# A change to a kernel

A Trainium2 kernel in raw Bass. Each change is traced through the code before it is run; then its result is given, and at the end why.

## The inputs

From the reference program:

~~~python
D_MODEL = 1024
BATCH = 1
SEQ = 256
DEPTH = 1
POOL_WINDOWS = (2, 4, 8, 16)
POOL_GROUPS = 4
POOL_CH = D_MODEL // 8
POOL_WIDTH = POOL_GROUPS * POOL_CH
CONV_WIDTH = D_MODEL // 2
CONV_K = 31
SGU_CHUNK = 128
SGU_HEADS = 4
SGU_HEAD_DIM = D_MODEL // 8
SGU_WIDTH = SGU_HEADS * SGU_HEAD_DIM
N_BRANCH = 3
BRANCH_WIDTH = 512
IN_WIDTH = POOL_WIDTH + 2 * CONV_WIDTH + 2 * SGU_WIDTH + N_BRANCH * D_MODEL
N_EXPERTS = 32
TOP_K = 4
D_FF = D_MODEL
SWIGLU_LIMIT = 7.0
SWIGLU_ALPHA = 1.702
MOE_BLOCK = 256
PLE_DIM = 256
EPS = 1e-6
kernel_name = "hybrid_pool_conv_sgu_moe_block"
_drawn_inputs = setup_inputs
def setup_inputs(seed: int = 0) -> dict:
    key = jax.random.key(seed)
    ks = iter(jax.random.split(key, 40))
    f32 = jnp.float32
    L, D = DEPTH, D_MODEL
    def nrm(shape, scale):
        return jax.random.normal(next(ks), shape, f32) * scale
    def gain(shape):
        return 1.0 + nrm(shape, 0.05)
    return {
        "x": nrm((BATCH, SEQ, D), 1.0),
        "p": nrm((L, BATCH, SEQ, PLE_DIM), 1.0),
        "mix_norm": gain((L, D)),
        "w_in": nrm((L, D, IN_WIDTH), D ** -0.5),
        "b_in": nrm((L, IN_WIDTH), 0.02),
        "pool_w": nrm((L, POOL_GROUPS, POOL_CH, POOL_CH), POOL_CH ** -0.5),
        "pool_scale": gain((L, POOL_WIDTH)),
        "conv_w": nrm((L, CONV_K, CONV_WIDTH), CONV_K ** -0.5),
        "conv_b": nrm((L, CONV_WIDTH), 0.02),
        "conv_norm_g": gain((L, CONV_WIDTH)),
        "conv_norm_b": nrm((L, CONV_WIDTH), 0.02),
        "sgu_norm_g": gain((L, SGU_WIDTH)),
        "sgu_norm_b": nrm((L, SGU_WIDTH), 0.02),
        "sgu_w": nrm((L, SGU_HEADS, SGU_CHUNK, SGU_CHUNK), 0.5 * SGU_CHUNK ** -0.5),
        "sgu_b": gain((L, SGU_HEADS, SGU_CHUNK)),
        "branch_w": nrm((L, N_BRANCH, BRANCH_WIDTH, D), BRANCH_WIDTH ** -0.5),
        "branch_b": nrm((L, N_BRANCH, D), 0.02),
        "w_out": nrm((L, D, D), D ** -0.5),
        "moe_norm": gain((L, D)),
        "router_w": nrm((L, D, N_EXPERTS), D ** -0.5),
        "router_b": nrm((L, N_EXPERTS), 0.01),
        "expert_w_up": nrm((L, N_EXPERTS, D, 2 * D_FF), D ** -0.5),
        "expert_b_up": nrm((L, N_EXPERTS, 2 * D_FF), 0.02),
        "expert_w_down": nrm((L, N_EXPERTS, D_FF, D), D_FF ** -0.5),
        "expert_b_down": nrm((L, N_EXPERTS, D), 0.02),
        "ple_norm": gain((L, D)),
        "ple_gate_w": nrm((L, D, D), D ** -0.5),
        "ple_proj_w": nrm((L, PLE_DIM, D), PLE_DIM ** -0.5),
        "final_norm": gain((D,)),
    }
def setup_inputs(seed=0):
    import zlib
    import numpy as np
    out = dict(_drawn_inputs(seed))
    spreads = {}
    factors = {'sgu_norm_b': 6.997,
     'expert_b_up': 6.664,
     'expert_b_down': 7.608,
     'ple_norm': 7.828,
     'conv_norm_b': 3.404,
     'sgu_norm_g': 3.917,
     'router_b': 3.415}
    for name, (base, spread) in spreads.items():
        noise = np.random.default_rng([zlib.crc32(name.encode()), seed]).standard_normal(out[name].shape)
        drawn = base * np.exp(spread * noise) if base else spread * noise
        out[name] = __import__('jax').numpy.asarray(drawn.astype(out[name].dtype))
    for name, factor in factors.items():
        out[name] = (out[name] * factor).astype(out[name].dtype)
    return out
~~~

## The kernel

This version passes the check below. Parts that the changes do not touch are left out, as marked.

~~~python
import math
from contextlib import ExitStack
import concourse.bass as bass
from concourse import mybir
F32 = mybir.dt.float32
F32R = mybir.dt.float32r
BF16 = mybir.dt.bfloat16
I32 = mybir.dt.int32
U32 = mybir.dt.uint32
ALU = mybir.AluOpType
ACT = mybir.ActivationFunctionType
AX = mybir.AxisListType.X
P = 128
T = 256
TT = T // P
D = 1024
KT = D // P
CH = 512
CT = CH // P
CONV_K = 31
POOL_PAD = 16
N_EXP = 32
TOP_K = 4
SLOTS = 64
ROUNDS = T // SLOTS
N_BRANCH = 3
BIAS_PARTS = 3
PLE = 256
EPS = 1e-6
LIMIT = 7.0
ALPHA = 1.702
SIG_MAX = 1.0 / (1.0 + math.exp(-ALPHA * LIMIT))
UNIT = 2048
UP_SLOTS, DOWN_SLOTS = 16, 4
BIG = 2 * UNIT
UP_ROWS, DOWN_ROWS = BIG // (2 * D), BIG // D
UP_UNITS, DOWN_UNITS = KT // UP_ROWS, KT // DOWN_ROWS
# ... lines 38 to 50 left out
POOL_BR, CONV_BR, SGU_BR = range(N_BRANCH)
# ... lines 52 to 60 left out
def mix_slot(unit):
    return unit % MIX_SLOTS, unit // MIX_SLOTS + (unit % MIX_SLOTS > 0)
# ... lines 63 to 71 stand in the diff
POOL_SUMS_UNIT, POOLED_UNIT, V_STATS_UNIT, V_NORM_UNIT = 7, 8, 10, 13
SGU_MATMUL_UNIT = 15
YA_UNIT = 19
BIAS_UNIT, SGU_UNIT = 16, 9
EARLY_EXPERT = 2
AHEAD = N_EXP - 4
def build(nc, x, p, mix_norm, w_in, b_in, pool_w, pool_scale, conv_w, conv_b, conv_norm_g,
# ... lines 79 to 81 left out
    with ExitStack() as ctx:
        def sb(name, shape, dt=F32):
            return ctx.enter_context(nc.sbuf_tensor(name, shape, dt))
        def sem(name):
            return ctx.enter_context(nc.semaphore(name))
# ... lines 87 to 90 left out
        xs = sb("xs", [P, TT, D])
# ... lines 92 to 108 left out
        extra = sb("extra", [P, 768])
        pick_bias = sb("pick_bias", [P, SLOTS], BF16)
        ident = sb("ident", [P, P])
# ... lines 112 to 118 left out
        before = sb("before", [P, P], BF16)
        slot_ids = sb("slot_ids", [P, 2, SLOTS])
        prm = sb("prm", [P, N_ROWS])
        pool_mix = sb("pool_mix", [P, CT, P])
        pT = sb("pT", [P, PLE // P, T])
        rb = sb("rb", [P, N_EXP])
        QPAD = ROUNDS * N_EXP + 2
        pos = sb("pos", [P, TT, QPAD])
        gate_w = sb("gate_w", [P, TT, QPAD])
# ... lines 128 to 183 left out
        ya_lo = nc.alloc_sbuf_tensor_at("ya_lo", [P, CT, T], F32R, offset=temp_at + 5856 * 4)
        yb_lo = nc.alloc_sbuf_tensor_at("yb_lo", [P, CT, T], F32R, offset=xs_at)
        yc_lo = nc.alloc_sbuf_tensor_at("yc_lo", [P, CT, T], F32R, offset=xs_at + D * 4)
        sig_gate = pooled
        RANKED = N_EXP + TOP_K
        logits = extra[:, 0:72].rearrange("p (a e) -> p a e", a=TT)
        marked = extra[:, 72:144].rearrange("p (a e) -> p a e", a=TT)
        shares = extra[:, 144:208].rearrange("p (a e) -> p a e", a=TT)
# ... lines 192 to 198 stand in the diff
        weightT = extra[:, 512:768].rearrange("p (a t) -> p a t", a=TT)
        sig = work[:, 2048:2560]
        glu = sig
# ... lines 202 to 207 left out
        act_cols = glu.rearrange("p (c r) -> p c r", r=DOWN_ROWS)
        act_rows = glu.rearrange("p (c r) -> p r c", r=DOWN_ROWS)
        up_units = up_ring[:, :, :].rearrange("p (s a) b -> p s (a b)", a=2)
        down_units = down_ring[:, :, :].rearrange("p (s a) b -> p s (a b)", a=2)
        hT_flat = hT[:, :, :].rearrange("p a b -> p (a b)")
        xe = hT_flat[:, 0:1024].rearrange("p (b m g s) -> p b m g s", b=2, m=4, g=2)
        rT = hT_flat.rearrange("p (a k t) -> p a k t", a=TT, k=KT)
# ... lines 215 to 221 stand in the diff
        final_out = up_ring[:, 9:10, :].rearrange("p a (b c) -> p (a b) c", b=TT)
        final_gain = work[:, 0:1024]
# ... lines 224 to 230 stand in the diff
            return ps[:, 1, P * (k - 6):P * (k - 5)]
        def quarter(bank, n=4):
            return ps[:, bank:bank + 2, :].rearrange("p a (b t) -> p (a b) t", t=T)[:, 0:n, :]
# ... lines 234 to 241 left out
        bdown_loaded = sem("bdown_loaded")
# ... lines 243 to 247 left out
        mix_loaded = [sem(f"mix_loaded{s}") for s in range(MIX_SLOTS)]
        up_loaded = [sem(f"up_loaded{s}") for s in range(2 * UP_UNITS)]
# ... lines 250 to 255 stand in the diff
        down_used = sem("down_used")
        consts_ready = sem("consts_ready")
# ... lines 258 to 276 left out
        act_half_ready = sem("act_half_ready")
# ... lines 278 to 327 left out
        logits_done = sem("logits_done")
# ... lines 329 to 331 left out
        pos_done = sem("pos_done")
        totals_done = sem("totals_done")
# ... lines 334 to 341 stand in the diff
        picked_ready = sem("picked_ready")
        pickedT_done = sem("pickedT_done")
        xe_ready = sem("xe_ready")
# ... lines 345 to 348 left out
        up_done = sem("up_done")
        lin_ready = sem("lin_ready")
        sig_ready = sem("sig_ready")
        prod_ready = sem("prod_ready")
# ... lines 353 to 355 left out
        y_ready = sem("y_ready")
        comb_done = sem("comb_done")
# ... lines 358 to 381 left out
        def gathered(q):
            if isinstance(q, int) and AHEAD + 2 <= q < N_EXP:
                return AHEAD + 2 if q == N_EXP - 1 else q + 1
            return q
        def xe_of(q, b):
            return last_xe if isinstance(q, int) and q == N_EXP - 1 else xe[:, b]
        def wait_past(eng, semaphore, value):
            if isinstance(value, int) and value <= 0:
# ... lines 390 to 396 stand in the diff
            if unit > LATE_HI_UNIT and unit % HI_BUFS == HI_BUFS - 1:
                return late_hi[:, :]
# ... lines 399 to 408 left out
        def _(sp):
            for a in range(TT):
                sp.dma_start(x_sb[:, a, :], x[0, a * P:(a + 1) * P, :]).then_inc(x_loaded[a], 16)
            def mix_source(u):
                if u < BRANCH_UNIT0:
                    col = CHUNKS[u // 2][1]
                    rows = (u % 2) * 512
# ... lines 416 to 430 left out
            for name, _ in PARAMS[4:]:
                rows = rows128(mixer_small[name])
                at = ROW[name] - EARLY_ROWS
# ... lines 434 to 443 stand in the diff
                sp.dma_start(up_units[:, first:first + 2, :].rearrange("p s b -> p (s b)"), rows[:, h, :]
                             ).then_inc(up_loaded[first], 16)
            def load_down(c, e):
                rows = expert_w_down[0, bass.ds(e, 1)].rearrange("a (p c r) n -> p (a c) (r n)", p=P, r=DOWN_ROWS)
                sp.dma_start(down_units[:, c, :], rows[:, c, :]).then_inc(down_loaded[c], 16)
# ... lines 449 to 475 left out
            rows = expert_w_up[0, 0].rearrange("(h p r) n -> p h r n", p=P, r=2 * UP_ROWS)
            for r in range(UP_ROWS):
                landed = single_rows_loaded if r == 0 else up_loaded[2]
                sp.wait_ge(w_used, OUT_UNIT0 + 1 + r)
                sp.dma_start(up_ring[:, RAW_SLOT + r, :], rows[:, 1, r, :]).then_inc(landed, 16)
# ... lines 481 to 486 left out
            def refill_up(q, j, e, units=range(UP_UNITS)):
                for c in units:
                    sp.wait_ge(up_used, UP_UNITS * (q - 2) + c + 1)
                    load_up(j, c, e)
            def refill_up_pairs(q, j, e, halves=range(2)):
                for h in halves:
                    sp.wait_ge(up_used, UP_UNITS * (q - 2) + 2 * h + 2)
                    load_up_pair(j, h, e)
            def refill_down(q, e, units=range(DOWN_UNITS)):
                for c in units:
                    sp.wait_ge(down_used, DOWN_UNITS * (q - 1) + c + 1)
                    load_down(c, e)
            def load_last_rows(j, e):
                c = UP_UNITS - 1
                rows = expert_w_up[0, e].rearrange("(h p k r) n -> p h k r n", p=P, k=2, r=UP_ROWS)
                for r in range(UP_ROWS):
                    landed = single_rows_loaded if r == 0 else up_loaded[UP_UNITS * j + c]
                    sp.dma_start(up_ring[:, 2 * (UP_UNITS * j + c) + r, :], rows[:, 1, 1, r, :]).then_inc(landed, 16)
# ... lines 505 to 509 left out
            def load_last_halves(e):
                c, n = DOWN_UNITS - 1, UNIT
                rows = expert_w_down[0, e].rearrange("(p c r) n -> p c (r n)", p=P, r=DOWN_ROWS)
                for half in range(2):
                    landed = last_half_loaded if half == 0 else down_loaded[c]
# ... lines 515 to 530 stand in the diff
            e = EARLY_LOADS
            refill_up_pairs(e, 0, e)
            refill_down(e - 1, e - 1)
            for q in range(e, e + 5):
                refill_up_pairs(q + 1, (q + 1) % 2, q + 1, [0])
# ... lines 536 to 546 stand in the diff
            refill_up(e, 0, e)
            refill_down(e, e)
            refill_up(e + 1, 1, e + 1, range(UP_UNITS - 1))
            sp.wait_ge(up_used, UP_UNITS * e)
            load_last_rows(1, e + 1)
            refill_down(e + 1, e + 1, range(DOWN_UNITS - 1))
            sp.wait_ge(down_used, DOWN_UNITS * (e + 1))
            load_last_halves(e + 1)
            sp.wait_ge(flag_ready, 1)
# ... lines 556 to 558 left out
            with sp.If(overflow > 0):
# ... lines 560 to 565 left out
                sp.wait_ge(up_used, UP_UNITS * ROUNDS * N_EXP)
# ... lines 567 to 574 left out
        def _(pool):
            nc.gpsimd.memset(ident[:, :], 0.0).then_inc(pool_order, 1)
# ... lines 577 to 604 left out
            pool.dma_start(pool_mix[:, :, :], pool_w[0].rearrange("g c d -> c g d")).then_inc(mats_loaded, 16)
# ... lines 606 to 622 left out
        def _(act):
# ... lines 624 to 637 left out
            for name, _ in PARAMS[:4]:
                rows = rows128(mixer_small[name])
# ... lines 640 to 647 left out
            def split(u):
                slot, turn = mix_slot(u)
# ... lines 650 to 663 left out
            def round_rest(part):
                rows = slice(N_EXP * part, N_EXP * (part + 1))
                return nc.scalar.activation(b_parts[rows, :], b_rest[rows, :], ACT.Copy)
            def round_biases(step):
                rows = slice(0, BIAS_PARTS * N_EXP)
# ... lines 669 to 681 left out
            for n, (name, col) in enumerate(CHUNKS):
# ... lines 683 to 719 left out
                if n == 6:
# ... lines 721 to 727 left out
                    nc.scalar.activation(ya_hi[:, :, :], yaT[:, :, :], ACT.Copy).then_inc(ya_hi_ready, 1)
# ... lines 729 to 732 left out
            nc.scalar.activation(yc_hi[:, :, :], uT[:, :, :], ACT.Copy).then_inc(yc_hi_ready, 1)
            split(BRANCH_UNIT0 + 3)
            act.wait_ge(var_done, 1)
            nc.scalar.activation(conv_rstd, ps[:, 5, 0:T], ACT.Sqrt, bias=eps).then_inc(conv_rms_ready, 1)
# ... lines 737 to 744 left out
            nc.scalar.activation(yb_hi[:, :, :], convT[:, :, :], ACT.Copy).then_inc(yb_hi_ready, 1)
            def round_merged(half):
                act.wait_ge(merged_ready, half + 1)
                nc.scalar.activation(m_hi[half][:, :, :], hT[:, 4 * half:4 * half + 4, :], ACT.Copy
# ... lines 749 to 752 left out
            split(BRANCH_UNIT0 + 7)
            round_merged(1)
# ... lines 755 to 761 stand in the diff
                                     ps[:, 2 * a + half, 0:256 * pairs], ACT.Copy).then_inc(rt_act, 1)
            act.wait_ge(x_ready, 1)
# ... lines 764 to 773 left out
            act.wait_ge(routT_done, 4)
            router_columns(1, 1, pairs=1)
# ... lines 776 to 783 stand in the diff
            act.wait_ge(top_ready, 1)
            nc.scalar.activation(shares[:, :, :], shares[:, :, :], ACT.Exp).then_inc(top_exp, 1)
# ... lines 786 to 799 stand in the diff
                act.wait_ge(down_used, DOWN_UNITS * (q + 1))
                nc.scalar.activation(y_sb, ps[:, Y, :], ACT.Copy).then_inc(y_ready, 1)
# ... lines 802 to 813 stand in the diff
                if not (isinstance(q, int) and q == N_EXP - 2):
                    copy_picked(q + 1)
                act.wait_ge(actT_done, q + 1)
                wait_past(act, down_used, DOWN_UNITS * q)
                nc.scalar.activation(actT[:, :, :, :].rearrange("p m g s -> p (m g s)"), ps[:, ACTT, :],
# ... lines 819 to 824 stand in the diff
                act.wait_ge(up_done, q + 1)
                act.wait_ge(prod_ready, 2 * q)
                nc.scalar.activation(sig, ps[:, GLU, :], ACT.Sigmoid, scale=ALPHA).then_inc(sig_ready, 1)
                act.wait_ge(down_used, DOWN_UNITS * q)
# ... lines 829 to 852 stand in the diff
                nc.scalar.activation(ple_sig[:, a, at:at + n], ps[:, FINAL_BANK[i], at % 512:at % 512 + n],
                                     ACT.Sigmoid, scale=rstd[:, a:a + 1]).then_inc(ple_sig_ready, 1)
            def tile_squares(i):
                a, at, n = FINAL[i]
                act.wait_ge(ple_x_ready, i + 1)
                own(nc.scalar.activation(xs[:, a, at:at + n], x_sb[:, a, at:at + n], ACT.Square,
# ... lines 859 to 910 left out
        def _(dve):
            steps = [0]
            def own(ins):
                steps[0] += 1
                ins.then_inc(dve_order, 1)
# ... lines 916 to 964 left out
            def bias_rest(step):
                rows = slice(0 if step == 0 else 2 * N_EXP, BIAS_PARTS * N_EXP)
# ... lines 967 to 1071 left out
            def gate_branch(i):
                br, half = BRANCH_ORDER[i]
                first, final = br == POOL_BR, br == CONV_BR
# ... lines 1075 to 1232 left out
            last.then_inc(gates_ready, 1)
            dve.wait_ge(gates_ready, 1)
            def scale_xe(q, b):
                dve.wait_ge(pickedT_done, gathered(q) + 2)
                nc.vector.tensor_tensor(xe_of(q, b), ps[:, GATHER, :].rearrange("p (m g s) -> p m g s", m=4, g=2),
                                        moe_gain_of(0, 4), ALU.mult).then_inc(xe_ready, 1)
            dve.wait_ge(totals_done, 1)
            own(nc.vector.reduce_max(most, ps[:, TOTALS, 0:N_EXP], AX))
            nc.vector.tensor_scalar(flag[:, 0:1], most, float(SLOTS), None, ALU.is_gt).then_inc(flag_ready, 1)
# ... lines 1242 to 1251 left out
            def expert_weights(q, e):
                wait_past(dve, up_done, q)
# ... lines 1254 to 1256 left out
            def gated_product(q):
                dve.wait_ge(up_done, q + 1)
                nc.vector.tensor_scalar(lin, ps[:, LIN, :], 1.0 + LIMIT, 1.0 - LIMIT, ALU.min, ALU.max
                                        ).then_inc(lin_ready, 1)
                dve.wait_ge(lin_ready, q + 1)
                dve.wait_ge(sig_ready, q + 1)
                nc.vector.scalar_tensor_tensor(out=lin, in0=ps[:, GLU, :], scalar=LIMIT, in1=lin, op0=ALU.min,
                                               op1=ALU.mult).then_inc(prod_ready, 1)
                dve.wait_ge(prod_ready, 2 * q + 1)
            def expert(q, e, j):
                expert_weights(q, e)
                ahead = isinstance(q, int) and q == AHEAD
                skip = isinstance(q, int) and q == N_EXP - 2
                if not skip:
                    dve.wait_ge(gather_done, q + (3 if isinstance(q, int) and q == AHEAD + 1 else 2))
                    half[0] = 1 - j
                    make_select(q + 1)
                gated_product(q)
                nc.vector.scalar_tensor_tensor(out=glu, in0=sig, scalar=SIG_MAX, in1=lin, op0=ALU.min,
                                               op1=ALU.mult).then_inc(prod_ready, 1)
                if ahead:
                    half[0] = j
                    make_select(N_EXP - 1)
                if not skip:
                    scale_xe(q + 1, 1 - j)
                if ahead:
# ... lines 1283 to 1297 stand in the diff
            overflow = dve.value_load(flag[0:1, 0:1], min_val=0, max_val=1)
            with dve.Fori(1, AHEAD // 2) as i:
                for j in range(2):
                    expert(2 * i + j, 2 * i + j, j)
            for q in range(AHEAD, N_EXP - 2):
                expert(q, q, q % 2)
            expert(N_EXP - 2, N_EXP - 2, 0)
            def finish(q):
                for h in range(2):
                    cols = slice(512 * h, 512 * (h + 1))
                    if h == 0:
                        dve.wait_ge(comb_done, comb_before(q) + 1)
                    nc.vector.tensor_tensor(x_sb[:, 0, cols], x_sb[:, 0, cols], ps[:, SUMS + h, :],
                                            ALU.add).then_inc(x_final, 1)
                for k in range(KT):
                    gain = ROW["ple_norm"] + k
                    if k % 4 == 0:
                        dve.wait_ge(xfT_done, k // 4 + 1)
                    nc.vector.tensor_scalar(h_hi[:, k, 0:P], final_columns(0, k), prm[:, gain:gain + 1], None,
                                            ALU.mult).then_inc(xf_hi_ready[0], 1)
                dve.wait_ge(comb_done, comb_before(q) + 2)
                nc.vector.tensor_tensor(x_sb[:, 1, :], x_sb[:, 1, :],
                                        ps[:, SUMS + 2:SUMS + 4, :].rearrange("p a b -> p (a b)"),
                                        ALU.add).then_inc(x_final, 1)
            def final_low_parts(a):
                for k in range(KT):
                    gain = ROW["ple_norm"] + k
                    dve.wait_ge(xf_hi_ready[a], k + 1)
                    nc.vector.scalar_tensor_tensor(
                        out=h_lo[:, k, P * a:P * (a + 1)], in0=final_columns(a, k),
                        scalar=prm[:, gain:gain + 1], in1=h_hi[:, k, P * a:P * (a + 1)].bitcast(F32),
                        op0=ALU.mult, op1=ALU.subtract).then_inc(xf_lo_ready, 1)
# ... lines 1330 to 1348 left out
            def final_norm_of(a):
# ... lines 1350 to 1352 left out
                for h in range(2):
                    cols = slice(h * 512, (h + 1) * 512)
                    nc.vector.tensor_scalar(final_out[:, a, cols], final_out[:, a, cols], frstd[:, a:a + 1], None,
                                            ALU.mult).then_inc(final_ready, 1)
# ... lines 1357 to 1393 left out
        def _(pe):
# ... lines 1395 to 1603 left out
            def router_sum(a):
                pe.wait_ge(partial_ready, a + 1)
                nc.tensor.matmul(ps[:, 6 + a, 0:N_EXP], partial[:, a * P:(a + 1) * P], fold[:, :], start=True,
                                 stop=True).then_inc(logits_done, 1)
# ... lines 1608 to 1635 left out
            def gather(q, b):
                pe.wait_ge(select_ready, gathered(q) + 1)
                pe.wait_ge(xe_ready, gathered(q) + 1)
# ... lines 1639 to 1643 left out
            def picked_to_columns(q):
                pe.wait_ge(picked_ready, gathered(q) + 1)
# ... lines 1646 to 1658 left out
            for c in range(2):
                for a in range(TT):
                    for g in range(2):
                        last = nc.tensor.matmul(ps[64 * g:64 * g + 64, FIRST[c], 0:256], select[:, 0, a, :],
                                                x_pairs[:, a, g, :, c, :], start=(a == 0), stop=(a == TT - 1))
                last.then_inc(gather_done, 1)
            first_to_columns(0)
# ... lines 1666 to 1694 stand in the diff
                        pe.wait_ge(single_rows_loaded, 32)
                    if by_row:
# ... lines 1697 to 1699 left out
                    elif j + c == 0 and not first:
                        pe.wait_ge(up_loaded[0], 16 * turn)
                    elif c % 2 == 0:
                        pe.wait_ge(up_loaded[UP_UNITS * j + c], 16 * turn + 16)
                    elif not joined(q, JOINED_UP):
                        pe.wait_ge(up_loaded[UP_UNITS * j + c], 16 * single_loads(q, 2, JOINED_UP))
                    for r in range(UP_ROWS):
                        k = UP_ROWS * c + r
                        if by_row and r == 1:
                            pe.wait_ge(up_loaded[UP_UNITS * j + c], 16 * single_loads(q, 2, JOINED_UP))
# ... lines 1710 to 1712 left out
                        for side in range(2):
                            for g in range(2):
                                ins = nc.tensor.matmul(ps[64 * g:64 * g + 64, GLU + side, :],
# ... lines 1716 to 1718 left out
                    ins.then_inc(up_used, 1)
                pe.wait_ge(pick_ready, q + 1)
                if first:
                    pe.wait_ge(fills_ready, 2)
                    pe.wait_ge(b_parts_ready, 1)
                for side in range(2):
                    for g in range(2):
                        ins = nc.tensor.matmul(ps[64 * g:64 * g + 64, GLU + side, :], pick_bias[:, :],
# ... lines 1727 to 1735 stand in the diff
            def act_columns(q):
                pe.wait_ge(prod_ready, 2 * q + 2)
                for m in range(4):
                    last = nc.tensor.transpose(ps[:, ACTT, m * P:(m + 1) * P], act_rows[:, m, :], ident[:, :])
                last.then_inc(actT_done, 1)
            def down(q, c, last=False):
                pe.wait_ge(actT_ready, q + 1)
                wait_past(pe, y_ready, q)
                if last and c == DOWN_UNITS - 1:
                    pe.wait_ge(last_half_loaded, 16)
                pe.wait_ge(down_loaded[c], 16 * q + 16)
                for r in range(DOWN_ROWS):
                    for g in range(2):
                        last = nc.tensor.matmul(ps[64 * g:64 * g + 64, Y, :], actT[:, r, c, :],
# ... lines 1750 to 1789 stand in the diff
                if not (isinstance(q, int) and q == N_EXP - 2):
                    picked_to_columns(q + 1)
# ... lines 1792 to 1816 stand in the diff
                    if by_half:
                        pe.wait_ge(last_half_loaded, 16)
                    else:
                        pe.wait_ge(down_loaded[c], 16 * q + 16)
                    for r in range(DOWN_ROWS):
                        if by_half and r == DOWN_ROWS // 2:
# ... lines 1823 to 1825 left out
                        for g in range(2):
                            ins = nc.tensor.matmul(ps[64 * g:64 * g + 64, Y, :], actT[:, r, c, :],
# ... lines 1828 to 1849 stand in the diff
                for k in range(first, last):
                    ins = nc.tensor.transpose(final_columns(a, k), x_sb[:, a, k * P:(k + 1) * P], ident[:, :])
                ins.then_inc(xfT_done, 1)
# ... lines 1853 to 1872 left out
            def last_stage():
# ... lines 1874 to 1884 left out
                for i in range(2, 5):
                    for w, h in ((g_hi, h_hi), (g_hi, h_lo), (g_lo, h_hi)):
# ... lines 1887 to 1893 stand in the diff
                with pe.Fori(N_EXP // 2, ROUNDS * N_EXP // 2) as i:
                    for j in range(2):
                        expert(2 * i + j, j, i)
                finish(ROUNDS * N_EXP - 1)
# ... lines 1898 to 1916 left out
~~~

## The check

Each version is built for the chip and then run in the instruction-level simulator with its race detector on. The run must end, and the outputs must be finite and agree with the reference within bounds. A version can fail by a data race, a semaphore race, a deadlock, NaN or inf, wrong values, a read of memory that it has not written, or a refusal by the build. The simulator fills memory that was never written with NaN and refuses most reads of bytes that still belong to an earlier tile. The race detector takes semaphore waits and drains, with what follows from them, as order. Queue order serves between TensorE's matmuls and transposes, except in the row-tile case below; on another engine it does not order a compute instruction's write after an earlier compute instruction's read, whatever the distance. It also counts as data races, when nothing orders them, two engines on one PSUM bank and 32-partition quadrant, reads included; two matmuls from different row tiles of one tiling mode into one bank and quadrant; and two Pool instructions in which different Q7 cores both read or both write the same 16 partitions, the cores being counted from each operand's start partition. A wait on an engine's compute instruction covers its earlier compute instructions. Most reads of SBUF or PSUM bytes last written under another tensor's name are refused, padding included.

## Change 1, to the kernel above

~~~diff
--- before.py
+++ after.py
@@ -63,9 +63,10 @@
 FINAL = [(0, 0, 512), (0, 512, 512), (1, 0, 512), (1, 512, 256), (1, 768, 256)]
 FINAL_BANK = [4, 5, 6, 7, 0]
 EARLY_LOADS = 16
-JOINED_UP = range(5, N_EXP - 6)
-UNROLLED = 6
-PROJ_FIRST, PROJ_PARTS = 10, 4
+JOINED_UP = range(4, N_EXP - 4)
+PROJ_PARTS = 4
+PAIRS = len(JOINED_UP) // 2 // PROJ_PARTS
+assert JOINED_UP.start + 2 * PAIRS * PROJ_PARTS == JOINED_UP.stop
 CONV_UNIT = 5
 TAPS_AFTER = {5: 2, 6: 2, 8: 1, 9: 2, 11: 2, 12: 2, 14: 2, 15: 2, 16: 2, 17: 2, 18: 3, 19: 2, 20: 3, 21: 3}
 assert sum(TAPS_AFTER.values()) == CONV_K - 1
@@ -192,7 +193,8 @@
         chosen = extra[:, 208:240].bitcast(BF16).rearrange("p (a e) -> p a e", a=TT)
         pos0 = extra[:, 240:304].rearrange("p (a e) -> p a e", a=TT)
         top = extra[:, 304:320].rearrange("p (a e) -> p a e", a=TT)
-        gateT = extra[0:N_EXP, 512:768]
+        gateT = xs[:, 0, 0:T]
+        b_down = xs[:, 1, 0:512]
         squared = work[:, 2048:2560].bitcast(BF16)
         partial = work[:, 2816:3072]
         lin = extra[:, 0:512]
@@ -215,7 +217,6 @@
         last_xe = xs[:, 0, 512:1024].rearrange("p (m g s) -> p m g s", m=4, g=2)
         actT = hT_flat[:, 1024:1536].rearrange("p (m g s) -> p m g s", m=4, g=2)
         y_sb = hT_flat[:, 1536:2048]
-        b_down = [pool_mix[0:N_EXP, :, :].rearrange("p a b -> p (a b)"), y_sb[0:N_EXP, :]]
         ple_w = b_rest[:, :].rearrange("p (c n) -> p c n", c=2)
         ple_proj = b_rest[:, :].rearrange("p (a n) -> p a n", a=TT)
         ple_sig = up_ring[:, 8:9, :].rearrange("p a (b c) -> p (a b) c", b=TT)
@@ -224,7 +225,7 @@
         ps = ctx.enter_context(nc.psum_tensor("ps", [P, 8, 512], F32))
         GLU, LIN, GATHER, Y, SUMS = 0, 1, 2, 3, 4
         ACTT, WT = GLU, LIN
-        FIRST, POS, TOTALS, GATE_T = (GATHER, Y), 4, 6, Y
+        FIRST, POS, TOTALS = (GATHER, Y), 4, 6
         def final_columns(a, k):
             return ps[:, 2 * a + k // 4, P * (k % 4):P * (k % 4 + 1)]
         def last_columns(k):
@@ -250,6 +251,7 @@
         down_loaded = [sem(f"down_loaded{s}") for s in range(DOWN_UNITS)]
         single_rows_loaded = sem("single_rows_loaded")
         early_row_loaded = sem("early_row_loaded")
+        early_unit_loaded = sem("early_unit_loaded")
         last_half_loaded = sem("last_half_loaded")
         w_used = sem("w_used")
         up_used = sem("up_used")
@@ -334,8 +336,6 @@
         gates_ready = sem("gates_ready")
         gateT_done = sem("gateT_done")
         gateT_ready = sem("gateT_ready")
-        bdown_done = sem("bdown_done")
-        bdown_added = sem("bdown_added")
         flag_ready = sem("flag_ready")
         select_ready = sem("select_ready")
         gather_done = sem("gather_done")
@@ -390,7 +390,7 @@
                 return
             eng.wait_ge(semaphore, value)
         def comb_before(q):
-            return TT * (q + 1)
+            return TT * q
         def raw_unit(unit):
             return up_ring[:, RAW_SLOT + mix_slot(unit)[0], :]
         def hi_unit(unit):
@@ -434,10 +434,10 @@
                 sp.dma_start(late_rows[at:at + rows.shape[0], :], rows).then_inc(late_rows_loaded, 16)
             sp.dma_start(tap_rows[0:CONV_K * CT, :], conv_w[0].rearrange("k (c n) -> (k c) n", n=P)
                           ).then_inc(late_rows_loaded, 16)
-            def load_up(j, c, e):
+            def load_up(j, c, e, landed=None):
+                landed = up_loaded[UP_UNITS * j + c] if landed is None else landed
                 rows = expert_w_up[0, bass.ds(e, 1)].rearrange("a (h p k r) n -> p (a h) k (r n)", p=P, k=2, r=UP_ROWS)
-                sp.dma_start(up_units[:, UP_UNITS * j + c, :], rows[:, c // 2, c % 2, :]
-                             ).then_inc(up_loaded[UP_UNITS * j + c], 16)
+                sp.dma_start(up_units[:, UP_UNITS * j + c, :], rows[:, c // 2, c % 2, :]).then_inc(landed, 16)
             def load_up_pair(j, h, e):
                 first = UP_UNITS * j + 2 * h
                 rows = expert_w_up[0, bass.ds(e, 1)].rearrange("a (h p r) n -> p (a h) (r n)", p=P, r=2 * UP_ROWS)
@@ -515,16 +515,19 @@
                     sp.dma_start(down_ring[:, 2 * c + half, :], rows[:, c, n * half:n * (half + 1)]
                                  ).then_inc(landed, 16)
             sp.wait_ge(up_used, 1)
-            load_up(0, 0, EARLY_EXPERT + 2)
+            e = JOINED_UP.start
+            load_up(0, 0, e, early_unit_loaded)
             refill_up(EARLY_EXPERT, 0, EARLY_EXPERT, range(1, UP_UNITS))
             refill_down(1, 1)
             refill_up(3, 1, 3)
             refill_down(2, 2)
-            refill_up(EARLY_EXPERT + 2, 0, EARLY_EXPERT + 2, range(1, UP_UNITS))
-            refill_down(3, 3)
-            refill_up_pairs(5, 1, 5)
-            refill_down(4, 4)
-            with sp.Fori(UNROLLED // 2, EARLY_LOADS // 2) as i:
+            sp.wait_ge(up_used, UP_UNITS * (e - 2) + 2)
+            load_up(0, 1, e, up_loaded[0])
+            refill_up_pairs(e, 0, e, [1])
+            refill_down(e - 1, e - 1)
+            refill_up_pairs(e + 1, 1, e + 1)
+            refill_down(e, e)
+            with sp.Fori(e // 2 + 1, EARLY_LOADS // 2) as i:
                 for j in range(2):
                     refill_up_pairs(2 * i + j, j, 2 * i + j)
                     refill_down(2 * i + j - 1, 2 * i + j - 1)
@@ -536,11 +539,11 @@
                 refill_down(q, q)
                 refill_up_pairs(q + 1, (q + 1) % 2, q + 1, [1])
             refill_down(e + 5, e + 5)
-            with sp.Fori(EARLY_LOADS // 2 + 3, N_EXP // 2 - 3) as i:
+            with sp.Fori(EARLY_LOADS // 2 + 3, JOINED_UP.stop // 2) as i:
                 for j in range(2):
                     refill_up_pairs(2 * i + j, j, 2 * i + j)
                     refill_down(2 * i + j, 2 * i + j)
-            for q in range(N_EXP - 6, N_EXP - 2):
+            for q in range(JOINED_UP.stop, N_EXP - 2):
                 refill_up(q, q % 2, q)
                 refill_down(q, q)
             e = N_EXP - 2
@@ -755,7 +758,6 @@
             split(BRANCH_UNIT0 + 8)
             split(BRANCH_UNIT0 + 9)
             nc.scalar.activation(small[:, 34:35], eps, ACT.Sqrt)
-            act.dma_start(b_down[0], expert_b_down[0, :, 0:512]).then_inc(bdown_loaded, 16)
             def router_columns(a, half, pairs=2):
                 k = 4 * half
                 nc.scalar.activation(rT[:, a, k:k + 2 * pairs, :].rearrange("p k t -> p (k t)"),
@@ -776,8 +778,6 @@
             act.wait_ge(half_ssq_ready, 1)
             nc.scalar.activation(rms[:, 1:2], half_ssq[:, 1:2], ACT.Sqrt, bias=half_mean, scale=1.0 / D
                                  ).then_inc(rms_ready, 1)
-            act.wait_ge(logits_done, 2)
-            act.dma_start(b_down[1], expert_b_down[0, :, 512:1024]).then_inc(bdown_loaded, 16)
             def copy_picked(q):
                 act.wait_ge(gather_done, gathered(q) + 2)
                 nc.scalar.activation(picked[:, :], ps[:, GATHER, :], ACT.Copy).then_inc(picked_ready, 1)
@@ -786,14 +786,12 @@
             act.wait_ge(gather_done, 2)
             nc.scalar.activation(picked[:, 256:512], ps[:, FIRST[1], 0:256], ACT.Copy).then_inc(first_copied, 1)
             nc.scalar.activation(small[:, 34:35], eps, ACT.Sigmoid)
-            act.wait_ge(gateT_done, 1)
-            nc.scalar.activation(gateT, ps[0:N_EXP, GATE_T, 0:T], ACT.Copy).then_inc(gateT_ready, 1)
             def split_gate(m):
                 act.wait_ge(ple_gate_loaded[m], 16)
                 nc.scalar.activation(g_hi[:, m, :], up_ring[:, m, :], ACT.Copy).then_inc(g_hi_ready, 1)
             def copy_weights(q):
                 act.wait_ge(weightT_done, q + 1)
-                act.wait_ge(comb_done, comb_before(q))
+                wait_past(act, comb_done, comb_before(q))
                 nc.scalar.activation(weightT[:, :, :].rearrange("p a t -> p (a t)"), ps[:, WT, 0:2 * P],
                                      ACT.Copy).then_inc(weightT_ready, 1)
             def copy_y(q):
@@ -802,12 +800,10 @@
             def copy_projection(part):
                 n = D // PROJ_PARTS
                 act.wait_ge(ple_proj_done, part + 1)
-                nc.scalar.activation(ple_proj[:, :, n * part:n * (part + 1)],
+                nc.scalar.activation(ple_proj[:, :, bass.ds(part * n, n)],
                                      ps[:, GATHER, :].rearrange("p (a n) -> p a n", a=TT), ACT.Copy
                                      ).then_inc(ple_proj_ready, 1)
-            def expert(q, part=None):
-                if part is not None:
-                    copy_projection(part)
+            def expert(q):
                 act.wait_ge(up_done, q + 1)
                 wait_past(act, prod_ready, 2 * q)
                 nc.scalar.activation(sig, ps[:, GLU, :], ACT.Sigmoid, scale=ALPHA).then_inc(sig_ready, 1)
@@ -819,6 +815,9 @@
                                      ACT.Copy).then_inc(actT_ready, 1)
                 if isinstance(q, int) and q == AHEAD:
                     copy_picked(N_EXP - 1)
+                if isinstance(q, int) and q == AHEAD + 1:
+                    act.wait_ge(gateT_done, 1)
+                    nc.scalar.activation(gateT, ps[:, GATHER, 0:T], ACT.Copy).then_inc(gateT_ready, 1)
                 copy_weights(q)
                 copy_y(q)
             def last_expert(q):
@@ -829,24 +828,25 @@
                 for half in range(2):
                     act.wait_ge(actT_half_done, half + 1)
                     nc.scalar.activation(actT[:, 2 * half:2 * half + 2, :, :].rearrange("p m g s -> p (m g s)"),
-                                         ps[:, (ACTT, GATHER)[half], 0:2 * P], ACT.Copy
+                                         ps[:, (GATHER, ACTT)[half], 0:2 * P], ACT.Copy
                                          ).then_inc(actT_half_ready, 1)
                 copy_weights(q)
-            for q in range(2):
+                act.wait_ge(down_used, DOWN_UNITS * (q + 1))
+                nc.scalar.activation(y_sb[:, 256:512], ps[:, Y, 256:512], ACT.Copy).then_inc(y_ready, 1)
+            for q in range(JOINED_UP.start):
                 expert(q)
             act.wait_ge(flag_ready, 1)
             overflow = act.value_load(flag[0:1, 0:1], min_val=0, max_val=1)
-            with act.Fori(1, PROJ_FIRST // 2) as i:
-                for j in range(2):
-                    expert(2 * i + j)
-            for part in range(PROJ_PARTS):
-                expert(PROJ_FIRST + part, part)
-            with act.Fori((PROJ_FIRST + PROJ_PARTS) // 2, AHEAD // 2) as i:
-                for j in range(2):
-                    expert(2 * i + j)
-            for q in range(AHEAD, N_EXP - 2):
+            with act.Fori(0, PROJ_PARTS) as part:
+                copy_projection(part)
+                with act.Fori(0, PAIRS) as i:
+                    for j in range(2):
+                        expert(JOINED_UP.start + 2 * PAIRS * part + 2 * i + j)
+            for i in range(2 * TT):
+                act.dma_start(b_down[N_EXP * i:N_EXP * (i + 1), :],
+                              expert_b_down[0, :, 512 * (i % 2):512 * (i % 2 + 1)]).then_inc(bdown_loaded, 16)
+            for q in range(AHEAD, N_EXP - 1):
                 expert(q)
-            expert(N_EXP - 2)
             def gate_sigmoid(i):
                 a, at, n = FINAL[i]
                 act.wait_ge(ple_gate_done, i + 1)
@@ -1283,15 +1283,21 @@
                     scale_xe(N_EXP - 1, None)
             def last_expert(q, e):
                 expert_weights(q, e)
-                gated_product(q)
+                dve.wait_ge(up_done, q + 1)
                 for h in range(2):
-                    rows = slice(2 * h, 2 * h + 2)
-                    nc.vector.scalar_tensor_tensor(
-                        out=act_cols[:, :, rows], in0=sig.rearrange("p (c r) -> p c r", r=DOWN_ROWS)[:, :, rows],
-                        scalar=SIG_MAX, in1=lin.rearrange("p (c r) -> p c r", r=DOWN_ROWS)[:, :, rows],
-                        op0=ALU.min, op1=ALU.mult).then_inc(act_half_ready, 1)
+                    def part(tile):
+                        return tile.rearrange("p (c r) -> p c r", r=DOWN_ROWS)[:, :, 2 * h:2 * h + 2]
+                    nc.vector.tensor_scalar(part(lin), part(ps[:, LIN, :]), 1.0 + LIMIT, 1.0 - LIMIT, ALU.min, ALU.max
+                                            ).then_inc(lin_ready, 1)
+                    dve.wait_ge(lin_ready, q + 1 + h)
+                    dve.wait_ge(sig_ready, q + 1)
+                    nc.vector.scalar_tensor_tensor(out=part(lin), in0=part(ps[:, GLU, :]), scalar=LIMIT, in1=part(lin),
+                                                   op0=ALU.min, op1=ALU.mult).then_inc(prod_ready, 1)
+                    dve.wait_ge(prod_ready, 2 * q + 1 + h)
+                    nc.vector.scalar_tensor_tensor(out=part(glu), in0=part(sig), scalar=SIG_MAX, in1=part(lin),
+                                                   op0=ALU.min, op1=ALU.mult).then_inc(act_half_ready, 1)
                 dve.wait_ge(down_used, DOWN_UNITS * (q + 1))
-                nc.vector.tensor_copy(y_sb, ps[:, Y, :]).then_inc(y_ready, 1)
+                nc.vector.tensor_copy(y_sb[:, 0:256], ps[:, Y, 0:256]).then_inc(y_ready, 1)
             for q in range(2):
                 expert(q, q, q)
             dve.wait_ge(flag_ready, 1)
@@ -1666,29 +1672,34 @@
             nc.tensor.matmul(ps[:, TOTALS, 0:N_EXP], ones[:, :], chosen[:, 0, :], start=True, stop=False)
             nc.tensor.matmul(ps[:, TOTALS, 0:N_EXP], ones[:, :], chosen[:, 1, :], start=False,
                              stop=True).then_inc(totals_done, 1)
-            def biases_to_tokens(a):
-                pe.wait_ge(flag_ready, 1)
-                for h in range(2):
-                    last = nc.tensor.matmul(ps[:, SUMS + 2 * a + h, :], gateT[:, a * P:(a + 1) * P], b_down[h],
-                                            start=True, stop=False)
-                last.then_inc(comb_done, 1)
+            def gates_to_columns(q):
+                pe.wait_ge(xe_ready, gathered(q + 1) + 2)
+                for a in range(TT):
+                    ins = nc.tensor.transpose(ps[:, GATHER, a * P:(a + 1) * P], gate_w[:, a, 0:ROUNDS * N_EXP],
+                                              ident[:, :])
+                ins.then_inc(gateT_done, 1)
+            def biases_to_tokens():
+                pe.wait_ge(gateT_ready, 1)
+                pe.wait_ge(bdown_loaded, 16 * 2 * TT)
+                for i in range(2 * TT):
+                    rows = slice(N_EXP * i, N_EXP * (i + 1))
+                    nc.tensor.matmul(ps[:, SUMS + i, :], gateT[rows, i // 2 * P:(i // 2 + 1) * P], b_down[rows, :],
+                                     start=False, stop=False)
             def gated_columns(w, side, g):
                 return w[:, D * side:D * (side + 1)].rearrange("p (n g r) -> p g n r", g=2, r=DOWN_ROWS)[:, g]
             def joined(q, loads):
                 return not isinstance(q, int) or q in loads
             def single_loads(q, step, loads):
                 return sum(e not in loads for e in range(q % step, q + 1, step))
-            def up(q, j, turn, first=False, part=None, last=False, early_result=False):
+            def up(q, j, turn, first=False, last=False, early_result=False):
                 pe.wait_ge(xe_ready, 1 if first else gathered(q) + 2)
                 wait_past(pe, actT_ready, q)
                 wait_past(pe, weightT_ready, q)
                 for c in range(UP_UNITS):
                     if first and c == 1:
                         pe.wait_ge(xe_ready, 2)
-                    if c == UP_UNITS - 1 and part is not None:
-                        ple_projection(part)
-                    if c == UP_UNITS - 2 and early_result:
-                        to_tokens(q - 1, 0)
+                    if early_result and c in (1, 2):
+                        to_tokens(q - 1, c - 1)
                     by_row = last and c == UP_UNITS - 1
                     early = c == 0 and isinstance(q, int) and q == EARLY_EXPERT
                     if first and c == 2:
@@ -1727,9 +1738,9 @@
                                                gated_columns(b_parts, side, g),
                                                start=False, stop=True)
                 ins.then_inc(up_done, 1)
-            def weight_columns(q):
+            def weight_columns(q, parts=1):
                 pe.wait_ge(weight_ready, q + 1)
-                pe.wait_ge(lin_ready, q + 1)
+                pe.wait_ge(lin_ready, q + parts)
                 for a in range(TT):
                     last = nc.tensor.transpose(ps[:, WT, a * P:(a + 1) * P], weight[:, a, :], ident[:, :])
                 last.then_inc(weightT_done, 1)
@@ -1750,40 +1761,34 @@
                                                 down_units[:, c, D * r + 512 * g:D * r + 512 * (g + 1)],
                                                 start=(c + r == 0), stop=(c + r == DOWN_UNITS + DOWN_ROWS - 2))
                 last.then_inc(down_used, 1)
-            def to_tokens(q, a, last=False):
+            def to_tokens(q, a, last=False, parts=1):
                 if a == 0:
-                    pe.wait_ge(y_ready, q + 1)
+                    pe.wait_ge(y_ready, q + parts)
                     pe.wait_ge(weightT_ready, q + 1)
+                fresh = isinstance(q, int) and q == 0
+                if fresh:
+                    pe.wait_ge(flag_ready, 1)
                 for g in range(2):
                     ins = nc.tensor.matmul(ps[:, SUMS + 2 * a + g, :], weightT[64 * g:64 * g + 64, a, :],
-                                           y_sb[64 * g:64 * g + 64, :], start=False, stop=last)
+                                           y_sb[64 * g:64 * g + 64, :], start=fresh, stop=last)
                 ins.then_inc(comb_done, 1)
-            def ple_projection(part):
+            def ple_projection(part, q):
                 n = D // PROJ_PARTS
                 pe.wait_ge(ple_proj_loaded, 16)
+                pe.wait_ge(xe_ready, q + 2)
                 for a in range(TT):
                     for k in range(PLE // P):
                         last = nc.tensor.matmul(ps[:, GATHER, n * a:n * (a + 1)], pT[:, k, a * P:(a + 1) * P],
-                                                ple_w[:, k, n * part:n * (part + 1)], start=(k == 0),
+                                                ple_w[:, k, bass.ds(part * n, n)], start=(k == 0),
                                                 stop=(k == PLE // P - 1))
                 last.then_inc(ple_proj_done, 1)
             def expert(q, j, turn, first=False, part=None, last=False):
-                up(q, j, turn, first=first, part=part, last=last)
-                if first:
-                    pe.wait_ge(gates_ready, 1)
-                    for a in range(TT):
-                        ins = nc.tensor.transpose(ps[0:N_EXP, GATE_T, a * P:(a + 1) * P], gate_w[:, a, 0:N_EXP],
-                                                  ident[:, :])
-                    ins.then_inc(gateT_done, 1)
+                up(q, j, turn, first=first, last=last)
                 if part is not None:
                     pe.wait_ge(ple_proj_ready, part + 1)
                 if not (isinstance(q, int) and q == N_EXP - 2):
                     gather(q + 1, 1 - j)
-                if first:
-                    pe.wait_ge(gateT_ready, 1)
-                    pe.wait_ge(bdown_loaded, 32)
-                    biases_to_tokens(0)
-                else:
+                if not first:
                     to_tokens(q - 1, 0)
                 weight_columns(q)
                 act_columns(q)
@@ -1792,25 +1797,27 @@
                 down(q, 0, last=last)
                 if isinstance(q, int) and q == AHEAD:
                     gather(N_EXP - 1, j)
-                if first:
-                    biases_to_tokens(1)
-                else:
+                if isinstance(q, int) and q == AHEAD + 1:
+                    gates_to_columns(q)
+                if not first:
                     to_tokens(q - 1, 1)
                 down(q, 1, last=last)
+                if isinstance(q, int) and q == AHEAD + 1:
+                    biases_to_tokens()
                 if isinstance(q, int) and q == AHEAD:
                     picked_to_columns(N_EXP - 1)
             def last_expert(q, j, turn):
                 up(q, j, turn, last=True, early_result=True)
-                to_tokens(q - 1, 1)
-                weight_columns(q)
                 keep_clock_up(GATHER, 8)
                 pe.wait_ge(actT_ready, q)
                 for half in range(2):
                     pe.wait_ge(act_half_ready, half + 1)
                     for m in range(2 * half, 2 * half + 2):
-                        ins = nc.tensor.transpose(ps[:, (ACTT, GATHER)[half], m % 2 * P:(m % 2 + 1) * P],
+                        ins = nc.tensor.transpose(ps[:, (GATHER, ACTT)[half], m % 2 * P:(m % 2 + 1) * P],
                                                   act_rows[:, m, :], ident[:, :])
                     ins.then_inc(actT_half_done, 1)
+                    if half == 0:
+                        weight_columns(q, 2)
                 pe.wait_ge(y_ready, q)
                 for c in range(DOWN_UNITS):
                     by_half = c == DOWN_UNITS - 1
@@ -1828,22 +1835,20 @@
                                                    down_units[:, c, D * r + 512 * g:D * r + 512 * (g + 1)],
                                                    start=(c + r == 0), stop=(c + r == DOWN_UNITS + DOWN_ROWS - 2))
                     ins.then_inc(down_used, 1)
-            def finish(q):
-                to_tokens(q, 0, last=True)
+            def finish(q, parts=1):
+                to_tokens(q, 0, last=True, parts=parts)
                 to_tokens(q, 1, last=True)
-            for q in range(UNROLLED):
+            for q in range(JOINED_UP.start):
                 expert(q, q % 2, q // 2, first=q == 0)
             pe.wait_ge(flag_ready, 1)
             overflow = pe.value_load(flag[0:1, 0:1], min_val=0, max_val=1)
-            with pe.Fori(UNROLLED // 2, PROJ_FIRST // 2) as i:
-                for j in range(2):
-                    expert(2 * i + j, j, i)
-            for part in range(PROJ_PARTS):
-                q = PROJ_FIRST + part
-                expert(q, q % 2, q // 2, part=part)
-            with pe.Fori((PROJ_FIRST + PROJ_PARTS) // 2, JOINED_UP.stop // 2) as i:
-                for j in range(2):
-                    expert(2 * i + j, j, i)
+            pe.wait_ge(early_unit_loaded, 16)
+            with pe.Fori(0, PROJ_PARTS) as part:
+                first = JOINED_UP.start + 2 * PAIRS * part
+                ple_projection(part, first)
+                with pe.Fori(0, PAIRS) as i:
+                    for j in range(2):
+                        expert(first + 2 * i + j, j, JOINED_UP.start // 2 + PAIRS * part + i, part=part)
             for q in range(JOINED_UP.stop, N_EXP - 1):
                 expert(q, q % 2, q // 2)
             def transpose_final(a, first=0, last=KT):
@@ -1887,7 +1892,7 @@
                         gate_pass((i,), w, h)
             with pe.If(overflow < 1):
                 last_expert(N_EXP - 1, 1, N_EXP // 2 - 1)
-                finish(N_EXP - 1)
+                finish(N_EXP - 1, 2)
                 last_stage()
             with pe.If(overflow > 0):
                 expert(N_EXP - 1, 1, N_EXP // 2 - 1, last=True)
~~~

### Trace

1. The diff in order.
   - Constants: `JOINED_UP = range(4, 28)`, `PROJ_PARTS = 4`, `PAIRS = 3`.
   - `gateT` moves to `xs[:, 0, 0:256]` and `b_down` to `xs[:, 1, 0:512]`. The old `b_down` and `GATE_T` go.
   - Semaphores: `early_unit_loaded` is new; `bdown_done` and `bdown_added` go.
   - `comb_before(q)` becomes `TT * q`.
   - Sync queue: `load_up` takes a semaphore, expert 4 is loaded differently, and loop bounds shift.
   - Scalar engine: the bias DMAs move after expert 27, the gate copy moves into expert 29, the projection moves into a nested loop, and the last expert copies half of `Y`.
   - Vector engine: the last expert works in two column halves and copies the other half of `Y`.
   - TensorE: gate transposes go to GATHER at expert 29, bias matmuls start at four row offsets, `to_tokens` gets `fresh`, the projection gets a nested loop, and `last_expert` is reordered.

2. Constants. 4 + 2·3·4 = 28 = `JOINED_UP.stop`, so the assert holds. In the nested loop q = 4+6·part+2i+j and turn = 2+3·part+i, so turn = q//2. It covers 4..27, and int experts resume at 28.

3. Is expert 4's unit 0 counted correctly? `load_up(0, 0, e, early_unit_loaded)` is covered by `pe.wait_ge(early_unit_loaded, 16)` ahead of the loop. Unit 1 waits `up_used` 4·2+2 = 10, which is expert 2's c=1, and increments `up_loaded[0]`. PE at q=4, c=0 waits 16·2 = 32, which is expert 0 plus this unit. c=1 is joined and needs no wait. At c=2 it waits 48 on `up_loaded[2]` (experts 0, 2, 4).
   - q=6: `up_loaded[0]` ≥ 48 from 0, 4, 6.
   - q=28: `up_loaded[0]` ≥ 224, from expert 0 and the 13 even experts 4..28, 14 in all. `up_loaded[1]` needs 16·3: 0, 2, 28, since expert 4's unit 1 no longer counts there.
   - q=31 by row: 1, 3, 29, 31 give 64.
   The sync queue loads 6..15, 16 to 21, 22..27 in pairs and 28, 29 singly. Counts agree.

4. SUMS now starts in `to_tokens(0, a)`, called from expert 1 with int q=0, so `start=True`, after `flag_ready`. It opens banks 4..7 once each. The Trainium skill's PSUM page says such a start clears the bank over the written quadrants; M=128 covers all four. Later calls and the biases use `start=False` and accumulate. `comb_done` is 2(q+1) after expert q. `copy_weights(q)` waits 2q, meaning all of q−1, and skips at 0. That also protects `y_sb` from `copy_y`. Closed.

5. Projection on GATHER. `pe.wait_ge(xe_ready, q + 2)` follows `scale_xe(q)`, the last reader of that gather. The result is copied before `pe.wait_ge(ple_proj_ready, part + 1)` lets `gather(q+1)` write. The scalar engine reaches `copy_projection(part)` after its expert `first-1`, which needs nothing of the projection. No cycle. The load of `ple_w` is left out.

6. Gates at expert 29. `gathered(30)` = 31, so the wait is 33. `xe_ready` is 31 for expert 29, 32 for 31 and 33 for 30, so GATHER is free. The scalar engine waits `gateT_done` after its actT copy; PE's `down(29, 0)` needed only that copy. Its later `comb_done` ≥ 58 is met by `to_tokens(28, 1)`, ahead of PE's `gateT_ready` wait. No deadlock. `bdown_loaded` gets 4·16 = 64, as waited.

7. Bias matmuls: rows 32i, bank 4+i, four different banks, so the four row tiles do not meet in one bank. `b_down` rows 32i hold half i%2, matching bank SUMS+i. `gateT` rows 32i come from round block i of `gate_w`; its filling is left out, as are other users of `xs`. `last_xe` at columns 512:1024 is disjoint from `gateT`. Nothing printed contradicts this.

8. Last expert, first part. Vector half 0 raises `lin_ready` to 32, half 1 to 33. `weight_columns(q, 2)` waits 33 before writing LIN, so both LIN reads are done. Does PE write GLU while the vector engine still reads half 1 of it? The swap sends half 0 to GATHER and half 1 to ACTT = GLU, after `act_half_ready` 2, when both GLU reads are done. The Sigmoid's read of GLU ends before the vector read through `sig_ready`. `prod_ready` 63 and 64 match the waits. `lin` halves are disjoint columns. `to_tokens(30, ·)` at c=1, 2 brings `comb_done` to 62, as `copy_weights(31)` wants. Closed.

9. Last expert, the evacuation of Y. The vector engine runs `dve.wait_ge(down_used, DOWN_UNITS * (q + 1))` and then `tensor_copy(y_sb[:, 0:256], ps[:, Y, 0:256])`. The scalar engine, after `copy_weights(q)`, runs `act.wait_ge(down_used, DOWN_UNITS * (q + 1))` and then `activation(y_sb[:, 256:512], ps[:, Y, 256:512], ACT.Copy)`. Both wait for the same value, 64. Y is index 3 of `[P, 8, 512]` F32: 512·4 = 2048 bytes, one whole bank. Both reads span all 128 partitions, hence all four quadrants.
   Does anything order the two? Each increments `y_ready`, but only PE's `finish(N_EXP - 1, 2)` then waits for 33; neither copy waits for the other. `copy_weights` depends on `weightT_done` and `comb_done` 62, both reached before or without the vector copy. The disjoint columns do not help: the PSUM page says accesses by two engines to one bank and quadrant collide, a ScalarE read with a VectorE read included, even at disjoint columns. The check counts that as a data race. Before the change a single vector copy took all 512 columns.

10. Is this path taken? PE runs `last_expert` under `overflow < 1`, the usual case: 256 tokens × 4 picks over 32 experts average 32 against 64 slots. The callers on the other two engines are left out, but PE's `finish(N_EXP - 1, 2)` needs two `y_ready` increments, which are these copies.

11. Weighing. Load counts, SUMS order, GATHER reuse and the halved product close. The unordered pair of reads on bank 3 holds on every schedule, since no wait separates them. The forecast is a data race from a PSUM bank conflict between the scalar and vector copies of Y in the last expert.

Verdict before the run: it fails with a data race (chance of passing: 4 in 100).

### Result

The version failed with a data race.

~~~text
PsumBankConflict: PSUM bank conflict (core 0): Activation READ(ps) and the earlier DVE READ(ps) both use PSUM bank 3, partitions 0-31, and nothing orders them: the earlier instruction is DVE instruction #583 and engine Activation is only synchronized with DVE instructions through #582.
Prior Instruction I-2030 : DVE TensorCopy wait:S[down_used]>=64 out=[dt.float32@hT_set+1536:[[2048, 128], [1, 256]]] in=[dt.float32@ps_set+1536:[[4096, 128], [1, 256]]]  update:S[y_ready]++1
Current Instruction I-1074 : ACT Activation wait:S[down_used]>=64 out=[dt.float32@hT_set+1792:[[2048, 128], [1, 256]]] in=[dt.float32@ps_set+1792:[[4096, 128], [1, 256]], 0, 1, 0] func=ActivationFunctionType.Copy  update:S[y_ready]++1
~~~

## Trying a fix

Step 9 found this. The earlier read, I-2030, is DVE's `tensor_copy` of `ps[:, Y, 0:256]`; the current one, I-1074, is ACT's copy of `ps[:, Y, 256:512]`. Both wait only for `down_used` 64. The split must follow quadrants, not columns; that needs no wait and keeps both copies.

~~~diff
--- before.py
+++ after.py
@@ -833,5 +833,5 @@
                 copy_weights(q)
                 act.wait_ge(down_used, DOWN_UNITS * (q + 1))
-                nc.scalar.activation(y_sb[:, 256:512], ps[:, Y, 256:512], ACT.Copy).then_inc(y_ready, 1)
+                nc.scalar.activation(y_sb[64:128, :], ps[64:128, Y, :], ACT.Copy).then_inc(y_ready, 1)
             for q in range(JOINED_UP.start):
                 expert(q)
@@ -1298,5 +1298,5 @@
                                                    op0=ALU.min, op1=ALU.mult).then_inc(act_half_ready, 1)
                 dve.wait_ge(down_used, DOWN_UNITS * (q + 1))
-                nc.vector.tensor_copy(y_sb[:, 0:256], ps[:, Y, 0:256]).then_inc(y_ready, 1)
+                nc.vector.tensor_copy(y_sb[0:64, :], ps[0:64, Y, :]).then_inc(y_ready, 1)
             for q in range(2):
                 expert(q, q, q)
~~~

The vector copy reads partitions 0-63 of bank 3 and the scalar copy 64-127, so they share no quadrant. Together they still write all of `y_sb`. Each still raises `y_ready` once, giving the 33 that `finish(N_EXP - 1, 2)` awaits before reading. `comb_done` then reaches 63 and 64, matching `comb_before`. The remaining risk is a fault in the final stage or in the bias values, which the first message could have hidden. Chance of passing: 87 in 100.

The patched version passed the check.

The pass confirms that quadrants 0-1 for the vector engine and 2-3 for the scalar engine need no order; the patched version was not run on a chip. The patch cures the fault: both copies may overlap and `parts` stays. "The split must follow quadrants" is too strong: one engine reading all of Y, or a wait between the copies, would also remove the conflict.

## Why change 1 failed

The deciding rule, in the check and on the Trainium skill's PSUM page, is that two engines may not use one bank and quadrant at once, reads and disjoint columns included. Before the change only one engine evacuated the last Y, so no order was needed.

A chip would be harmed too when the reads overlap, which the shared release makes likely (not run). The page's measurements of such reads show the collision error and mostly wrong data for the readers.

The trace in hindsight. The forecast was right; step 9 decided it.

Step 4 is false in "`comb_done` is 2(q+1) after expert q": `expert(q)` issues `to_tokens(q - 1, ...)`, so the count is 2q when that call ends; 2(q+1) comes with q's tokens, in the next call.

Step 6 is false in "needed only that copy": `down(29, 0)` also waits for `y_ready` ≥ 29 and `down_loaded[0]`; both stem from earlier work, so no cycle follows.

Step 10 rested on left-out callers; the message settles that both copies run. The patched version keeps the loads, bias matmuls and projection of steps 3 to 7, whose left-out parts (`ple_w`, `gate_w`) its pass settles for the check.

To carry over. When a PSUM evacuation is split by columns between the scalar and vector engines, check whether both halves lie in one bank and quadrant; if so, the two reads need an order between them, not just a shared wait on the producing matmul, or a split by quadrants instead.
